# A change to a kernel

A Trainium2 kernel in raw Bass. Each change is traced through the code before it is run; then its result is given, and at the end why.

## The inputs

From the reference program:

~~~python
D_MODEL = 1024
BATCH = 1
SEQ = 256
DEPTH = 2
D_FF = 2816
N_NORMS = 6
EPS = 1e-6
HEAD_DIM = 64
CONV_CH = 512
CONV_K = 31
SWA_HQ = 8
SWA_HKV = 2
SWA_G = SWA_HQ // SWA_HKV
WINDOW = 128
BLK = 128
FOX_H = 16
AB_IN = 2 * CONV_CH + SWA_HQ * HEAD_DIM + 2 * SWA_HKV * HEAD_DIM
AB_OUT = CONV_CH + SWA_HQ * HEAD_DIM
FOX_IN = 3 * FOX_H * HEAD_DIM + FOX_H
FOX_OUT = FOX_H * HEAD_DIM
NEG = -1e30
CHUNK = 64
N_A_LAYERS = DEPTH // 2
N_B_LAYERS = DEPTH - N_A_LAYERS
A_HEADS = 8
A_DQK = D_MODEL // 16
A_DV = D_MODEL // 8
A_QK = A_HEADS * A_DQK
A_V = A_HEADS * A_DV
A_IN = 2 * A_QK + 2 * A_V + 2 * A_HEADS
B_HEADS = 16
B_DH = D_MODEL // B_HEADS
B_DIM = B_HEADS * B_DH
LEFT_CHUNKS = 8
BAND = (LEFT_CHUNKS + 1) * CHUNK
MAX_REL = 256
N_REL = 2 * MAX_REL + 1
D_FF_2 = -(-8 * D_MODEL // (3 * 256)) * 256
NEG_INIT = -1e30
_drawn_inputs = setup_inputs
def setup_inputs(seed=0):
    out = dict(first_inputs(seed))
    for name, value in second_inputs(seed + 1).items():
        if name != "x":
            out[name + "_2"] = value
    return out
def setup_inputs(seed=0):
    import zlib
    import numpy as np
    out = dict(_drawn_inputs(seed))
    spreads = {}
    factors = {'a_g_head_2': 4.106, 'b_rel_bias_2': 8.0, 'kv_norm_g_2': 5.711}
    for name, (base, spread) in spreads.items():
        noise = np.random.default_rng([zlib.crc32(name.encode()), seed]).standard_normal(out[name].shape)
        drawn = base * np.exp(spread * noise) if base else spread * noise
        out[name] = __import__('jax').numpy.asarray(drawn.astype(out[name].dtype))
    for name, factor in factors.items():
        out[name] = (out[name] * factor).astype(out[name].dtype)
    return out
~~~

## The kernel

This version passes the check below. Parts that the changes do not touch are left out, as marked.

~~~python
import itertools
from contextlib import ExitStack
import concourse.bass as bass
from concourse import mybir
F32 = mybir.dt.float32
F32R = mybir.dt.float32r
BF16 = mybir.dt.bfloat16
ALU = mybir.AluOpType
ACT = mybir.ActivationFunctionType
AX_X = mybir.AxisListType.X
P = 128
S = 256
# ... lines 13 to 19 left out
RING = 3
CH = 512
CB = CH // P
TAPS = 31
# ... lines 24 to 30 left out
SWA, FOX, MLSTM, REL = range(4)
# ... lines 32 to 38 left out
DECAYS = {"k0": (0,), "q0": (1, 2, 3)}
# ... lines 40 to 50 left out
PHASES = 4
TURNS = 8
PE_CB = 3
def plan():
# ... lines 55 to 65 left out
        for form, what, n in chunks:
# ... lines 67 to 74 left out
    mixer(SWA, [("glu", "a0", 2), ("glu", "a1", 2), ("feature", "q0", 2), ("both", "kv", 1)],
# ... lines 76 to 78 left out
    mixer(FOX, [("token", "v0", 2), ("gates", "z", 0), ("token", "v1", 2), ("sums", "c", 0),
                ("feature", "k0", 2), ("feature", "k1", 2), ("feature", "q0", 2), ("feature", "q1", 2)],
          ("norm_g", 1, 2), ("norm_g", 1, 3))
    ffn(3, ("norm_g", 1, 4), ("norm_g", 1, 5), 1)
    mixer(MLSTM, [("token", "v0", 2), ("gates", "z", 0), ("token", "o0", 2), ("sums", "c", 0),
                  ("token", "o1", 2), ("feature", "k0", 2), ("feature", "q0", 2), ("token", "v1", 2)],
          ("norm_mix_g_2", 0), None)
    ffn(4, ("norm_ffn_g_2", 0), None, 2)
    mixer(REL, [("token", "v0", 2), ("token", "v1", 2), ("feature", "k0", 2), ("feature", "k1", 2),
                ("again", ("norm_mix_g_2", 1), 0), ("feature", "q0", 2), ("feature", "q1", 2)],
# ... lines 89 to 129 left out
        at = steps.index(s) + 1
# ... lines 131 to 148 left out
def program(nc, A, out):
# ... lines 150 to 154 left out
    with ExitStack() as ctx:
        def sb(name, shape, dt=F32):
            return ctx.enter_context(nc.sbuf_tensor(name, shape, dt))
        def sem(name):
            return ctx.enter_context(nc.semaphore(name))
# ... lines 160 to 206 left out
        a_pad = sb("a_pad", [P, TAPS - 1 + S])
        xn_blocks = xn[:, :, :].rearrange("p t n -> p (t n)").rearrange("p (b n) -> p b n", n=S)
        a_late = xn_blocks[:, 0:PE_CB, :]
        acc_odd = xn_blocks[:, 3, :]
        acc = xn_blocks[:, 4:8, :]
        a_phases = mx[:, :, :].rearrange("p a b -> p (a b)")[:, 0:PE_CB * 4 * (TAPS - 1 + S)]\
            .rearrange("p (b c n) -> p b c n", b=PE_CB, c=4)
        conv_stand = [v.rearrange("p (g n) -> p g n", n=32) for v in (vt[:, 0, :], vt[:, 1, :], junk[:, :])]
        conv_phases = qs[0:TURNS, 0:2 * PE_CB, :].rearrange("p a b -> p (a b)")
        v_swa_t = kt[:, 1, :]
        v_swa = qs[:, 4, :].rearrange("p (t n) -> p t n", t=T)
        conv_rows = kt[0:TAPS + 3, 4:6, :].rearrange("p a b -> p (a b)")
        conv_cols = sb("conv_cols", [P, CB, TAPS + 3])
# ... lines 220 to 250 left out
        ps = ctx.enter_context(nc.psum_tensor("ps", [P, 8, 512], F32))
# ... lines 252 to 271 left out
        rel_landed = sem("rel_landed")
        zw_landed = sem("zw_landed")
        og_landed = sem("og_landed")
        consts_made = sem("consts_made")
        dve_step = sem("dve_step")
        act_step = sem("act_step")
        rstd_made = sem("rstd_made")
        xn_made = sem("xn_made")
        prstd_made = sem("prstd_made")
        normed_y = sem("normed_y")
        x_added = sem("x_added")
        turned = sem("turned")
        xt_hi_made = sem("xt_hi_made")
        xt_lo_made = sem("xt_lo_made")
        gu_tile0 = sem("gu_tile0")
        gu_copied = sem("gu_copied")
        gu_summed = sem("gu_summed")
        gate_scaled = sem("gate_scaled")
        up_scaled = sem("up_scaled")
        silu_made = sem("silu_made")
        hid_made = sem("hid_made")
        border_hi_half = sem("border_hi_half")
        gu_first_half = sem("gu_first_half")
        gate_first_half = sem("gate_first_half")
        up_first_half = sem("up_first_half")
        silu_first_half = sem("silu_first_half")
        hid_first_half = sem("hid_first_half")
        ht_hi_first_half = sem("ht_hi_first_half")
        ht_lo_first_half = sem("ht_lo_first_half")
        r_diag_made = sem("r_diag_made")
        r_row_turned = sem("r_row_turned")
        r_row_made = sem("r_row_made")
        y_tile0 = sem("y_tile0")
        ht_turned = sem("ht_turned")
        ht_hi_made = sem("ht_hi_made")
        ht_lo_made = sem("ht_lo_made")
        gates_made = sem("gates_made")
        proj_read = sem("proj_read")
        proj_scaled = sem("proj_scaled")
        lf_made = sem("lf_made")
        aug_made = sem("aug_made")
        z_rows_made = sem("z_rows_made")
        by_32_made = sem("by_32_made")
        lf_step = sem("lf_step")
        conv_turned = sem("conv_turned")
        a_made = sem("a_made")
        a_turned = sem("a_turned")
        a_late_made = sem("a_late_made")
        glu_gated = sem("glu_gated")
        q_copied = sem("q_copied")
        k_swa_made = sem("k_swa_made")
        v_swa_turned = sem("v_swa_turned")
        v_swa_made = sem("v_swa_made")
        conv_ready = sem("conv_ready")
        conv_stands = sem("conv_stands")
        phases_padded = sem("phases_padded")
        conv_spread = sem("conv_spread")
        conv_summed = sem("conv_summed")
        conv_made = sem("conv_made")
        mean_made = sem("mean_made")
        centered = sem("centered")
        squared = sem("squared")
        var_made = sem("var_made")
        conv_rstd = sem("conv_rstd")
        conv_normed = sem("conv_normed")
        conv_hi = sem("conv_hi")
        conv_lo = sem("conv_lo")
        scores_made = sem("scores_made")
        qk_made = sem("qk_made")
        rel_masked = sem("rel_masked")
        top_made = sem("top_made")
        prob_made = sem("prob_made")
        rmass_made = sem("rmass_made")
        prob_normed = sem("prob_normed")
        prob_turned = sem("prob_turned")
        prob_t_made = sem("prob_t_made")
        o_made = sem("o_made")
        o_hi_made = sem("o_hi_made")
        o_lo_made = sem("o_lo_made")
        hs_made = sem("hs_made")
        hs_sq = sem("hs_sq")
        hs_gated = sem("hs_gated")
        hs_rstd = sem("hs_rstd")
        stored = sem("stored")
        def rows(w, k0, n, c0, width):
            return w[k0:k0 + n * P, bass.ds(c0, width)].rearrange("(k p) c -> p k c", p=P)
        def ffn_weights(s):
            i = s["index"]
            if s["block"] == 1:
                return [A[n][i // 2, i % 2] for n in ("ffn_w_gate", "ffn_w_up", "ffn_w_down")]
            return [A[n][i - 4] for n in ("ffn_w_gate_2", "ffn_w_up_2", "ffn_w_down_2")]
        IN_W = {SWA: A["ab_w_in"][0], FOX: A["fox_w_in"][0], MLSTM: A["a_w_in_2"][0]}
        OUT_W = {SWA: A["ab_w_out"][0], FOX: A["fox_w_out"][0], MLSTM: A["a_w_out_2"][0],
                 REL: A["b_w_o_2"][0]}
        IN_COL = {(SWA, "a"): 0, (SWA, "q"): 2 * CH, (SWA, "kv"): 3 * CH,
                  (FOX, "q"): 0, (FOX, "k"): D, (FOX, "v"): 2 * D, (FOX, "z"): 3 * D,
                  (MLSTM, "q"): 0, (MLSTM, "k"): 512, (MLSTM, "v"): 1024, (MLSTM, "o"): 2048,
                  (MLSTM, "z"): 3072, (REL, "k"): 0, (REL, "v"): D, (REL, "q"): 0}
        def proj_source(s):
            m, what = s["mixer"], s["what"]
            if what in ("kv", "z"):
                return IN_W[m], IN_COL[m, what]
            part, at = what[0], int(what[1])
            w = (A["w_kv_2"] if part in "kv" else A["b_w_q_2"][0]) if m == REL else IN_W[m]
            return w, IN_COL[m, part] + (256 if part == "a" else 512) * at
        def next_splits(make):
            state = [0]
            def upto(last):
                while state[0] <= min(last, n_pieces - 1):
                    make(state[0])
                    state[0] += 1
            def skip_to(p):
                state[0] = p
# ... lines 385 to 501 left out
        def _(pool):
# ... lines 503 to 534 left out
            def weigh(m):
                piece = [s["piece"] for s in steps if s["kind"] == "mix" and s["mixer"] == m][0] + 1
                raw_piece, hi_piece, lo_piece = (v[piece % RING] for v in (raw, w_hi, w_lo))
                for u in range(PAIRS[m]):
                    h, pr = 2 * (PAIR0[m] + u), prob[u % 3]
                    pool.wait_ge(rmass_made, RMASS0[m] + u + 1)
                    for q in range(T):
                        cols = slice(P * q, P * q + P * (q + 1))
# ... lines 543 to 546 left out
                    if 2 <= u < 6:
                        part = slice(512 * (u - 2), 512 * (u - 1))
# ... lines 549 to 560 left out
            const(nc.gpsimd.memset(causal_b[:, :], 0.0))
            select(causal_b[:, :].rearrange("p (g n) -> p g n", g=3)[:, 0:3:2, :], [[0, 2], [-1, P]], 0, 1, NEG, ALU.is_ge)
            for cols, base in ((slice(0, P), 0), (slice(P, 3 * P), P)):
                const(nc.gpsimd.iota(dist[:, cols], pattern=[[-1, cols.stop - cols.start]], base=base,
                                     channel_multiplier=1, allow_small_or_imprecise_dtypes=True))
            for h in range(8):
                pool.wait_ge(consts_made, n_const)
                const(nc.gpsimd.tensor_scalar(alibi_b[:, h, :], dist[:, :], -2.0 ** -(h + 1), None, ALU.mult))
            select(alibi_b[:, :, 0:P], [[0, 8], [-1, P]], 0, 1, NEG, ALU.is_ge)
            select(alibi_b[:, :, P:3 * P], [[0, 8], [-1, S]], P, 1, NEG, ALU.is_ge)
            select(alibi_b[:, :, P:3 * P], [[0, 8], [1, S]], -1, -1, NEG, ALU.is_ge)
            const(nc.gpsimd.memset(lf[:, :, :], 0.0))
            const(nc.gpsimd.memset(ig[:, :, :], 0.0))
            const(nc.gpsimd.memset(a_pad[:, :], 0.0))
            const(nc.gpsimd.memset(conv_phases, 0.0))
            const(nc.gpsimd.memset(zw[:, :, 16:32], 0.0))
            assert n_const == N_CONST, n_const
            pool.wait_ge(raw_landed[1], 32)
            gain_load(1)
            pool.dma_start(conv_rows[0:TAPS, :], A["conv_w"][0]).then_inc(small_landed, 16)
            for n, name in enumerate(("conv_b", "conv_ln_g", "conv_ln_b")):
                pool.dma_start(conv_rows[TAPS + n:TAPS + n + 1, :], A[name]).then_inc(small_landed, 16)
            pool.dma_start(sinks[:, :], spread(A["swa_sinks"][0])).then_inc(small_landed, 16)
            pool.wait_ge(consts_made, N_CONST)
            late = A["conv_w"][0][:, (CB - PE_CB) * P:CH]
            for n in range(PHASES):
                turns = len(range(n, TAPS, PHASES))
                by_group = conv_phases[0:turns, :].rearrange("q (g s c) -> q g s c", s=PHASES, c=32)
                pool.dma_start(by_group[:, :, n, :], late[n:TAPS:PHASES, :].rearrange("q (g c) -> q g c", c=32))\
                    .then_inc(small_landed, 16)
            gate_columns(FOX)
            for u, s in enumerate(gained):
                if u + 2 < len(gained):
                    ahead = gained[u + 2]
                    if ahead.get("loads") == MLSTM:
                        pool.wait_ge(gates_made, GATES[FOX] + 1)
                        pool.wait_ge(lf_made, 1)
                        gate_columns(MLSTM)
                        pool.wait_ge(x_added, 4 * ahead["post"]["at"])
                        pool.dma_start(og_gain, spread(A["a_g_head_2"][0])).then_inc(og_landed, 16)
                    if ahead.get("loads") == REL:
                        pool.wait_ge(hs_made, T * HEADS[MLSTM])
                        table = A["b_rel_bias_2"]
                        pool.dma_start(mx[:, :, :], bass.AP(table.tensor, table.offset + MAX_REL_1 - (P - 1),
                                                            [[1, P], [N_REL, 16], [1, S]])).then_inc(rel_landed, 16)
                        pool.wait_ge(rel_landed, 16)
                        nc.gpsimd.memset(mx[0:64, :, 0:64], NEG).then_inc(rel_masked, 1)
                    gain_load(u + 2)
                    if s is last_gain[FOX]:
                        weigh(FOX)
                    if s is last_gain[REL]:
                        weigh(REL)
                    if s["kind"] == "pre" and s["to_swa"]:
# ... lines 614 to 625 stand in the diff
            def link(ins):
                nonlocal n_step
                n_step += 1
                ins.then_inc(act_step, 1)
            def linked():
                if n_step:
                    act.wait_ge(act_step, n_step)
            def hi(p, more=0, more_landed=0):
                slot = p % RING
                act.wait_ge(raw_landed[slot], landed(p) + more_landed)
                if p >= RING or not isinstance(more, int):
                    act.wait_ge(piece_used, p - RING + 1 + more)
                nc.scalar.copy(w_hi[slot][:, :], raw[slot][:, :]).then_inc(hi_made, 1)
            hi_upto, hi_skip = next_splits(hi)
            def border_hi(p, part):
                slot, cols = p % RING, slice(part * PIECE // 2, (part + 1) * PIECE // 2)
                act.wait_ge(raw_landed[slot], landed(p))
                act.wait_ge(piece_used, p - RING + 1)
                nc.scalar.copy(w_hi[slot][:, cols], raw[slot][:, cols]).then_inc(hi_made if part else border_hi_half, 1)
            def first_hi(k):
                part = slice(512 * k, 512 * (k + 1))
                act.wait_ge(first_landed[k], 32)
                nc.scalar.copy(w_hi[0][:, part], raw[0][:, part]).then_inc(first_hi_made if k < 3 else hi_made, 1)
            def root(src, ln, dst, eps_tile, made):
                linked()
                link(nc.scalar.activation(ln, src, ACT.Ln, bias=eps_tile))
                linked()
                nc.scalar.activation(dst, ln, ACT.Exp, scale=-0.5).then_inc(made, 1)
            def post_square(s, t):
                if s["g"] is None:
                    return
                if t == 0:
                    act.wait_ge(y_tile0, s["y"] + 1)
                else:
                    act.wait_ge(piece_used, s["piece"])
                linked()
                if s["at_normed"]:
                    act.wait_ge(normed_y, 4 * (s["at_normed"] - 1) + 2 * t + 2)
                link(nc.scalar.activation(junk[:, :].rearrange("p (b n) -> p b n", b=2), y_bank(t),
                                          ACT.Square, scale=D ** -0.5 / s["scale"],
                                          accum_out=pssq[:, t:t + 1]))
                eps = epst if s["scale"] == 1.0 else eps4t
                root(pssq[:, t:t + 1], plnv[:, t:t + 1], prstd[:, t:t + 1], eps[:, 0:1], prstd_made)
            def pre_square(s, t):
                if s["post"]:
                    act.wait_ge(x_added, 4 * s["post"]["at"] + 2 * t + 2)
                else:
                    for n in ((0, 1), (2,))[t]:
                        act.wait_ge(x_landed[n], 16)
                linked()
                link(nc.scalar.activation(junk[:, :], x[:, t, :], ACT.Square, scale=D ** -0.5,
                                          accum_out=ssq[:, t:t + 1]))
                root(ssq[:, t:t + 1], lnv[:, t:t + 1], rstd[:, t:t + 1], epst[:, 0:1], rstd_made)
# ... lines 679 to 831 left out
            def proj_swa(s):
                what, b0, last = s["what"], half_of(s), s["piece"] + s["n"] - 1
                if s["form"] == "glu":
                    g = int(what[1])
                    if g == 0:
                        act.wait_ge(conv_turned, 1)
                        nc.scalar.copy(conv_cols[:, :, :],
                                       ps[:, 7, 0:CB * (TAPS + 3)].rearrange("p (b n) -> p b n", b=CB))\
# ... lines 840 to 842 left out
                    else:
# ... lines 844 to 846 left out
                        nc.scalar.copy(a_late[:, 0, :], ps[:, 3, 0:S]).then_inc(a_late_made, 1)
# ... lines 848 to 858 left out
                elif what == "q0":
                    act.wait_ge(a_turned, 2)
                    nc.scalar.copy(a_late[:, 1:3, :], ps[:, 7, :].rearrange("p (b n) -> p b n", b=2))\
                        .then_inc(a_late_made, 1)
                    hi_upto(last + RING - 1)
                    act.wait_ge(piece_used, last + 1)
                    for odd in range(2):
                        r = slice(64 * odd, 64 * odd + 64)
# ... lines 867 to 875 left out
            def probs(m, u):
# ... lines 877 to 888 left out
                for e in range(2):
                    for q in range(T):
                        cols = slice(P * q, P * q + P * (q + 1))
# ... lines 892 to 925 left out
            def mix_swa(s):
# ... lines 927 to 938 left out
                twos = [slice(2 * g, 2 * g + 2) for g in range(2)]
# ... lines 940 to 949 left out
                for g, two in enumerate(twos):
                    act.wait_ge(conv_normed, g + 1)
                    for b in (2 * g, 2 * g + 1):
                        link(nc.scalar.activation(a_sq[:, b, :], a_in[:, b, :], ACT.Silu,
                                                  bias=conv_cols[:, b, TAPS + 2:TAPS + 3],
                                                  scale=conv_cols[:, b, TAPS + 1:TAPS + 2]))
# ... lines 956 to 959 left out
            def pair_squares(u):
# ... lines 961 to 974 left out
                if u % 2:
                    act.wait_ge(hs_sq, u + 1)
                    four = slice(2 * u - 2, 2 * u + 2)
# ... lines 978 to 1007 left out
        def _(dve):
# ... lines 1009 to 1021 left out
            lo_upto, lo_skip = next_splits(lo)
            def border_lo(p, part):
                slot, cols = p % RING, slice(part * PIECE // 2, (part + 1) * PIECE // 2)
# ... lines 1025 to 1029 left out
            def first_lo():
                for k in range(4):
                    part = slice(512 * k, 512 * (k + 1))
# ... lines 1033 to 1082 left out
            def turn(s, *groups):
                for g in groups:
                    t, half, bank = group_place(s, g)
                    dve.wait_ge(xt_hi_made, 4 * s["turn"] + g + 1)
                    place = (slice(None), slice(4 * half, 4 * half + 4), slice(t * P, (t + 1) * P))
                    nc.vector.tensor_tensor(xt_lo[place], ps[:, bank, :].rearrange("p (k n) -> p k n", k=4),
                                            xt_hi[place].bitcast(F32), ALU.subtract).then_inc(xt_lo_made, 1)
            def norms(s):
# ... lines 1091 to 1105 left out
                if post:
                    lo_upto(p)
# ... lines 1108 to 1115 left out
                lo_upto(p + RING - 1)
# ... lines 1117 to 1125 left out
            def ffn(s):
# ... lines 1127 to 1131 left out
                def chunk_(c, odd, more=0):
# ... lines 1133 to 1135 left out
                    for n, dst in enumerate((sg, hid)):
                        if n == 1:
                            dve.wait_ge(ht_lo_made, NC * f + c)
                        two = slice(GU_LOOP + 2 * n, GU_LOOP + 2 * n + 2)
# ... lines 1140 to 1161 left out
                    dve.wait_ge(*((silu_made, (NC + 1) * (f + 1)) if k else (silu_first_half, f + 1)))
                    dve.wait_ge(*((up_scaled, (NC - 1) * (f + 1)) if k else (up_first_half, f + 1)))
                    nc.vector.tensor_tensor(hid[:, k, :], hid[:, k, :], sg[:, k, :], ALU.mult)\
                        .then_inc(hid_made if k else hid_first_half, 1)
                    dve.wait_ge(*((ht_hi_made, NC * (f + 1)) if k else (ht_hi_first_half, f + 1)))
                    nc.vector.tensor_tensor(ht_lo[0][:, k, :], hid[:, k, :], ht_hi[0][:, k, :].bitcast(F32),
                                            ALU.subtract).then_inc(ht_lo_made if k else ht_lo_first_half, 1)
                for t in range(T):
                    dve.wait_ge(silu_made, (NC + 1) * f + t + 1)
                    nc.vector.scalar_tensor_tensor(out=hid[:, t, :], in0=ps[:, GU_BANKS[0][t], FC:2 * FC],
                                                   scalar=rstd[:, t:t + 1], in1=sg[:, t, :],
                                                   op0=ALU.mult, op1=ALU.mult).then_inc(hid_made, 1)
                diagonals()
                lo(p + 3)
                lo(p + 4)
                dve.wait_ge(ht_hi_made, NC * f + 1)
                hidden_lo(ps[:, HT_BANK, :].rearrange("p (k n) -> p k n", k=2), 0)
                lo(p + 5)
                dve.wait_ge(r_row_made, s["r"] + 1)
                chunk_(1, 1)
                with dve.Fori(2, NC - 1, 2) as c:
                    chunk_(c, 0, 3 * (c - 1))
                    chunk_(c + 1, 1, 3 * c)
                last_half(0)
                last_half(1)
                end = p + 3 * NC
                if end in borders:
                    border_lo(end, 0)
                lo_skip(end + 1)
            def taps(first, last):
                for j in range(first, last):
                    dst, tap, shifted = (acc[:, 0, :], acc_odd)[j % 2], conv_cols[:, 0, j:j + 1], a_pad[:, j:j + S]
                    if j >= 2:
                        dve.wait_ge(conv_made, j - 1)
                        ins = nc.vector.scalar_tensor_tensor(out=dst, in0=shifted, scalar=tap, in1=dst,
                                                             op0=ALU.mult, op1=ALU.add)
                    elif j == 0:
                        ins = nc.vector.tensor_scalar(dst, shifted, tap, conv_cols[:, 0, TAPS:TAPS + 1],
                                                      ALU.mult, ALU.add)
                    else:
                        ins = nc.vector.tensor_scalar(dst, shifted, tap, None, ALU.mult)
                    ins.then_inc(conv_made, 1)
                if last == TAPS:
                    dve.wait_ge(conv_made, TAPS)
                    nc.vector.tensor_tensor(acc[:, 0, :], acc[:, 0, :], acc_odd, ALU.add).then_inc(conv_made, 1)
            def proj_swa(s):
                what, b0, last = s["what"], half_of(s), s["piece"] + s["n"] - 1
                if s["form"] == "glu":
                    g = int(what[1])
                    if g == 0:
                        dve.wait_ge(rstd_made, T * (s["stat"] + 1))
                        diagonals()
                    else:
# ... lines 1215 to 1221 stand in the diff
                                                             scalar=rstd[:, t:t + 1], in1=sg[:, t, :],
# ... lines 1223 to 1228 stand in the diff
                        dve.wait_ge(conv_ready, 1)
                        n = 4 * TURNS
                        for b in range(PE_CB):
                            ins = nc.vector.tensor_tensor(
                                conv_stand[b], ps[:, 7, S + n * b:S + n * (b + 1)].unsqueeze(2).to_broadcast([P, n, 32]),
                                by_32[:, :].unsqueeze(1).to_broadcast([P, n, 32]), ALU.mult)
                        ins.then_inc(conv_stands, 1)
# ... lines 1236 to 1252 stand in the diff
                after = steps[steps.index(s) + 1]
                if after["kind"] == "again":
                    lo_upto(last + RING - 2)
                    turn(after, 0, 1)
                    lo_upto(last + RING - 1)
                    turn(after, 2, 3)
                if what == EARLY.get(m):
                    lo_upto(last)
                    for u in range(AHEAD[m]):
                        tops(m, u)
                    for u in range(AHEAD[m]):
                        normalise(m, u)
                decays = DECAYS.get(what) if m == MLSTM else None
                if decays:
                    lo_upto(last + 1)
                    for u in decays:
                        if u == 3:
                            lo_upto(last + RING - 1)
                        tops(m, u)
                if m == MLSTM and what == "v1":
                    lo_upto(last)
                    normalise(m, 0)
                    normalise(m, 1)
                    lo_upto(last + 1)
                    hs(0)
                    lo_upto(last + RING - 1)
                    hs(1)
                    gated(0)
                if s.get("first"):
                    dve.wait_ge(rstd_made, T * (s["stat"] + 1))
                    diagonals()
                if s["scaled"]:
                    lo_upto(last + (1 if what == EARLY.get(m) or decays else RING - 1))
                    blocks, at = ps[:, half_of(s):half_of(s) + 4, 0:S], 4 * int(what[1])
                    dve.wait_ge(piece_used, last + 1)
                    dve.wait_ge(r_row_made, s["r"] + 1)
                    if what[0] == "k":
                        ins = nc.vector.tensor_tensor(kt[:, at:at + 4, :], blocks, r_by(4), ALU.mult)
                    else:
                        ins = nc.vector.scalar_tensor_tensor(out=qs[:, at:at + 4, :], in0=blocks, scalar=DH ** -0.5,
                                                             in1=r_by(4), op0=ALU.mult, op1=ALU.mult)
                    ins.then_inc(proj_scaled, 1)
                if what != EARLY.get(m) and not (m == MLSTM and what == "q0"):
                    lo_upto(last + RING - (after["kind"] != "proj"))
                if form == "gates":
                    base = LF_STEPS * (m == MLSTM)
                    dve.wait_ge(*evacuated(s["chunk"] + 1))
                    dve.wait_ge(zw_landed, 32 * (1 + (m == MLSTM)))
                    for t in range(T):
                        ins = nc.vector.tensor_tensor(z[:, t, :], z[:, t, :], z_bias[:, :], ALU.add)
                    ins.then_inc(lf_step, 1)
                    dve.wait_ge(lf_step, base + 1)
                    nc.vector.scalar_tensor_tensor(out=z_neg[:, :, :], in0=z[:, :, :], scalar=-1.0, in1=z[:, :, :],
# ... lines 1306 to 1367 left out
            def tops(m, u):
# ... lines 1369 to 1371 left out
                if m == REL:
# ... lines 1373 to 1376 left out
                    for e in range(2):
                        for q in range(T):
                            cols = slice(P * q, P * q + P * (q + 1))
# ... lines 1380 to 1416 left out
            def mix(s):
# ... lines 1418 to 1431 left out
                lo_upto(p + RING)
            def mix_mlstm(s):
# ... lines 1434 to 1438 left out
                lo_upto(p + RING - 1)
# ... lines 1440 to 1442 left out
                lo_upto(p + RING)
            def mix_swa(s):
# ... lines 1445 to 1451 left out
                lo_upto(p + RING - 1)
# ... lines 1453 to 1464 left out
            def conv_block(b):
                dve.wait_ge(conv_summed, b + 1)
                at = CB - PE_CB + b
                nc.vector.tensor_scalar(acc[:, at, :], ps[:, CONV_BANKS[b], 0:S], conv_cols[:, at, TAPS:TAPS + 1],
# ... lines 1469 to 1476 left out
            def normalise(m, u):
                n, h = PAIR0[m] + u, 2 * (PAIR0[m] + u)
                two = slice(h, h + 2)
                dve.wait_ge(prob_made, n + 1)
                pr = decay[u] if m == MLSTM else prob[u % 3]
                if m == MLSTM:
                    dve.wait_ge(qk_made, u + 1)
                    for e in range(2):
                        for q in range(T):
                            cols = slice(P * q, P * q + P * (q + 1))
# ... lines 1487 to 1506 left out
                for q in range(T):
                    cols = slice(P * q, P * q + P * (q + 1))
# ... lines 1509 to 1511 left out
            twos = [slice(2 * g, 2 * g + 2) for g in range(2)]
# ... lines 1513 to 1545 left out
            for s in steps:
# ... lines 1547 to 1554 left out
                elif k == "again":
                    lo_upto(s["piece"] + RING - 1)
# ... lines 1557 to 1564 left out
                elif k == "out":
                    lo_upto(s["piece"] + 4)
        @block.tensor
        def _(pe):
# ... lines 1569 to 1587 left out
            def x_blocks(kb, t):
                place = (slice(None), kb, slice(t * P, (t + 1) * P))
# ... lines 1590 to 1602 left out
            def half_product(o, p, half, t, ends=(0, KB - 1), part=range(4)):
                w = [v[p % RING] for v in (w_hi, w_lo)]
                for k in part:
                    kb = 4 * half + k
                    cols = slice(512 * k, 512 * (k + 1))
                    ins = three(o, *x_blocks(kb, t), w[0][:, cols], w[1][:, cols], kb == ends[0], kb == ends[1])
                return ins
            def conv_weights(part):
                if part == 0:
                    pe.wait_ge(small_landed, 16 * 9)
                    for b in range(CB):
                        nc.tensor.transpose(ps[:, 7, b * (TAPS + 3):(b + 1) * (TAPS + 3)],
                                            conv_rows[:, b * P:(b + 1) * P], ident[0:TAPS + 3, 0:TAPS + 3])
                for g in ((0, 1) if part == 0 else range(2, 4 * PE_CB)):
# ... lines 1617 to 1621 left out
            def turn_glu(g, places):
                pe.wait_ge(*evacuated(g + 1))
                for b in range(2):
                    for t in range(T):
                        ins = nc.tensor.transpose(places[b][:, t * P:(t + 1) * P], hid[:, t, b * P:(b + 1) * P],
                                                  ident[:, :])
                ins.then_inc(a_turned, 1)
            def first_product(s, banks, tile0):
                p, pre = s["piece"], steps[steps.index(s) - 1]
                turn_at = 4 * s["after_turn"]
                def blocks(t, half, part, low=False, start=False, stop=False):
# ... lines 1633 to 1638 left out
                for t in range(T):
                    pe.wait_ge(xt_hi_made, turn_at + 2 * t + 1)
                    pe.wait_ge(hi_made, p + 1)
                    blocks(t, 0, 0, start=True)
                    turn(pre, 2 * t + 1)
                    split(p)
                    blocks(t, 0, 0, low=True)
                    pe.wait_ge(xt_lo_made, turn_at + 2 * t + 1)
                    ins = blocks(t, 0, 1)
# ... lines 1648 to 1651 left out
                    blocks(t, 1, 0)
# ... lines 1653 to 1657 left out
                    blocks(t, 1, 1)
                split(p + 1)
                for t in range(T):
                    ins = blocks(t, 1, 0, low=True, stop=True)
# ... lines 1662 to 1670 left out
            def opening_product(s, banks):
                pre = steps[steps.index(s) - 1]
                def blocks(t, half, part, low=False, start=False, stop=False):
# ... lines 1674 to 1682 left out
                blocks(0, 0, 0, start=True)
                turn(pre, 1)
                pe.wait_ge(xt_lo_made, 1)
                blocks(0, 0, 1)
                split(0)
                blocks(0, 0, 0, low=True)
                turn(pre, 2)
                pe.wait_ge(xt_hi_made, 3)
                blocks(1, 0, 0, start=True)
                turn(pre, 3)
                blocks(1, 0, 0, low=True)
                pe.wait_ge(xt_lo_made, 3)
                blocks(1, 0, 1).then_inc(piece_used, 1)
                pe.wait_ge(hi_made, 2)
                pe.wait_ge(xt_hi_made, 4)
                for t in range(T):
                    blocks(t, 1, 0)
                pe.wait_ge(xt_lo_made, 4)
                for t in range(T):
                    blocks(t, 1, 1)
                split(1)
                blocks(0, 1, 0, low=True, stop=True).then_inc(gu_tile0, 1)
                blocks(1, 1, 0, low=True, stop=True).then_inc(piece_used, 1)
# ... lines 1706 to 1711 left out
            def ffn(s):
                f, p = s["index"], s["piece"]
                def last_gate_up(q):
                    for half in range(2):
                        slot = (q + half) % RING
                        split(q + half)
                        for bs in ((0, 1, 2, 3),) if half == 0 else ((0, 2), (1, 3)):
                            for k in range(4):
                                kb = 4 * half + k
                                col = [slice(512 * k + b * P, 512 * k + (b + 1) * P) for b in range(4)]
# ... lines 1722 to 1728 left out
                def gate_up(q, more=0, first=False):
                    groups = ((1, 3), (0, 2)) if first else ((0, 1, 2, 3),)
                    for half in range(2):
                        slot = (q + half) % RING
                        col = lambda k, b: slice(512 * k + b * P, 512 * k + (b + 1) * P)
# ... lines 1734 to 1747 left out
                def down_block(q, k, t, odd, start=False, stop=False, between=None):
                    h = (slice(None), k, slice(t * P, (t + 1) * P))
                    col = [slice(k * D + n * 512, k * D + (n + 1) * 512) for n in range(2)]
# ... lines 1751 to 1807 left out
            def proj(s):
# ... lines 1809 to 1817 left out
                if what == "q0" and m == SWA:
                    pe.wait_ge(a_made, 1)
                    pe.wait_ge(a_late_made, 1)
                    pe.wait_ge(conv_stands, 1)
                elif what == "kv":
                    pe.wait_ge(a_late_made, 2)
                    pe.wait_ge(r_row_made, s["r"] + 1)
                if form == "gates":
                    pe.wait_ge(consts_made, N_CONST)
                    pe.wait_ge(zw_landed, 32 * (1 + (m == MLSTM)))
                    for n, (first, xs) in enumerate(itertools.product((0, 4), (xt_hi, xt_lo))):
                        for g in range(4):
                            ins = nc.tensor.matmul(ps[32 * g:32 * g + 32, Z_BANK, 0:S], zw[:, first + g, :],
                                                   xs[:, first + g, :].bitcast(F32), start=n == 0, stop=n == 3)
                    ins.then_inc(gates_made, 1)
                elif form == "sums":
                    pe.wait_ge(lf_made, 1 + (m == MLSTM))
                    last = m != MLSTM
                    for t in range(T):
                        o = ps[:, SUMS_BANK, t * P:(t + 1) * P]
                        ins = nc.tensor.matmul(o, lf[:, t, :], upper[:, :], start=True, stop=last and t == 0)
                        if t == 1:
                            ins = nc.tensor.matmul(o, lf[:, 0, :], ones[:, :], start=False, stop=last)
                        if m == MLSTM:
                            ins = nc.tensor.matmul(o, ig[:, t, :], ident[:, :], start=False, stop=True)
                    ins.then_inc(gates_made, 1)
                elif form == "both":
                    split(p)
                    slot = p % RING
                    wh, wl = (w[slot][:, :].rearrange("p (k n) -> p k n", k=KB) for w in (w_hi, w_lo))
                    for kb in range(KB):
                        ends = (kb == 0, kb == KB - 1)
                        ins = threes([(ps[:, b0 + b, 0:S], xt_hi[:, kb, :], xt_lo[:, kb, :],
                                       wh[:, kb, b * P:(b + 1) * P], wl[:, kb, b * P:(b + 1) * P], *ends)
                                      for b in range(2)], stands="w")
                    ins.then_inc(piece_used, 1)
                else:
                    if m == MLSTM and what in ("q0", "v1"):
                        pe.wait_ge(prob_made, PAIR0[m] + (1 if what == "q0" else 3))
                    for half in range(2):
                        slot = (p + half) % RING
                        split(p + half)
                        by_two = twice and half == 0
                        if twice and half == 1:
                            pe.wait_ge(xt_lo_made, 4 * (s["after_turn"] + 1))
                        for two, k in ((two, k) for two in ((0, 2) if by_two else (0,)) for k in range(4)):
                            if two and k == 0:
                                pe.wait_ge(xt_lo_made, 4 * (s["after_turn"] + 1))
                            kb = 4 * half + k
                            ends = (kb == 0, kb == KB - 1)
                            cols = slice(512 * k, 512 * (k + 1))
                            wh, wl = w_hi[slot][:, cols], w_lo[slot][:, cols]
                            if form in ("token", "glu"):
                                ins = threes([(ps[:, b0 + t, :], *x_blocks(kb, t), wh, wl, *ends)
                                              for t in range(T)])
                                if kb == 1 and steps[steps.index(s) - 1]["form"] == "gates":
                                    z_by_token(m)
                            else:
# ... lines 1876 to 1881 stand in the diff
                        if half == 0 and s.get("spread"):
# ... lines 1883 to 1890 stand in the diff
                        if half == 0 and what == EARLY.get(m):
                            pe.wait_ge(*evacuated(s["chunk"]))
                            for u in range(AHEAD[m]):
                                scores(m, u)
                        if m == MLSTM and half == 0:
                            pairs_inside(s, 0, 3)
            def pairs_inside(s, half, k):
                at = (s["what"], half, k)
                if at in (("k0", 0, 3), ("q0", 0, 3), ("v1", 0, 1)):
                    pe.wait_ge(*evacuated(s["chunk"]))
                if at == ("k0", 0, 3):
                    scores(MLSTM, 0)
                elif at == ("q0", 0, 3):
                    scores(MLSTM, 1)
                    scores(MLSTM, 2)
                elif at == ("q0", 1, 2):
                    scores(MLSTM, 3)
                elif at == ("v1", 0, 1):
                    qk(0)
                    qk(1)
                elif at == ("v1", 0, 2):
                    turn_probs(s, 0)
                elif at == ("v1", 0, 3):
                    values(MLSTM, 0)
                    turn_probs(s, 1)
# ... lines 1916 to 1923 stand in the diff
                    for c in range(4):
                        at = PHASES * q
                        ins = nc.tensor.matmul(ps[32 * c:32 * c + 32, CONV_BANKS[b], 0:S],
                                               conv_stand[b][:, TURNS * c + q, :], a_phases[:, b, c, at:at + S],
                                               start=q == 0, stop=q == TURNS - 1)
                ins.then_inc(conv_summed, 1)
            def mix_swa(s):
                o, q, half = s["out"], s["out"]["piece"], out_half(s["out"], 0)
                pe.wait_ge(k_swa_made, 1)
                scores(SWA, 0)
                scores(SWA, 1)
                pe.wait_ge(*evacuated(chunks_before(s)))
                for t in range(T):
                    ins = nc.tensor.transpose(ps[:, V_SWA_BANK, t * P:(t + 1) * P], v_swa_t[:, t * P:(t + 1) * P],
                                              ident[:, :])
                ins.then_inc(v_swa_turned, 1)
                conv_block(0)
                turn_probs(s, 0)
                scores(SWA, 2)
                conv_block(1)
                turn_probs(s, 1)
                scores(SWA, 3)
                conv_block(2)
                pe.wait_ge(conv_made, TAPS + 1 + 2)
                values(SWA, 0)
                turn_probs(s, 2)
                pe.wait_ge(conv_made, TAPS + 1 + 3)
                values(SWA, 1)
                over_channels(acc, MEAN_BANK).then_inc(mean_made, 1)
                turn_probs(s, 3)
                values(SWA, 2)
                values(SWA, 3)
                pe.wait_ge(o_lo_made, O_PAIR0[SWA] + 2)
                split(q)
                for t in range(T):
                    half_product(ps[:, 2 * t, :], q, half, t, (4 * half, None), range(2))
                pe.wait_ge(squared, 2)
                over_channels(a_sq, VAR_BANK).then_inc(var_made, 1)
                pe.wait_ge(o_lo_made, O_PAIR0[SWA] + PAIRS[SWA])
                for t in range(T):
                    ins = half_product(ps[:, 2 * t, :], q, half, t, (None, None), range(2, 4))
                ins.then_inc(piece_used, 1)
                pe.wait_ge(conv_rstd, 1)
                out_piece(o, 1)
            rows = [slice(64 * e, 64 * e + 64) for e in range(2)]
            def products(q, k, banks, start, stop):
                for c, qt, key in SEGMENTS:
                    for e in range(2):
                        ins = nc.tensor.matmul(ps[:, banks + e, c:c + P], q[rows[e], qt * P:(qt + 1) * P],
                                 k[rows[e], key * P:(key + 1) * P], start=start,
                                 stop=stop and (start or c == 2 * P))
                return ins
            def qk(u):
# ... lines 1977 to 2181 left out
~~~

## The check

Each version is built for the chip and then run in the instruction-level simulator with its race detector on. The run must end, and the outputs must be finite and agree with the reference within bounds. A version can fail by a data race, a semaphore race, a deadlock, NaN or inf, wrong values, a read of memory that it has not written, or a refusal by the build. The simulator fills memory that was never written with NaN and refuses most reads of bytes that still belong to an earlier tile.

## Change 1, to the kernel above

~~~diff
--- before.py
+++ after.py
@@ -614,12 +614,13 @@
                         for pad in (slice(0, TAPS - 1), slice(S + TAPS - PHASES, S + TAPS - 1)):
                             nc.gpsimd.memset(a_phases[:, :, :, pad], 0.0).then_inc(phases_padded, 1)
                         pool.wait_ge(phases_padded, 2)
-                        pool.wait_ge(a_late_made, 2)
-                        for c in range(4):
-                            for n in range(PHASES):
-                                at = TAPS - 1 - n
-                                pool.dma_start(a_phases[32 * n:32 * n + 32, :, c, at:at + S],
-                                               a_late[32 * c:32 * c + 32, :, :]).then_inc(conv_spread, 16)
+                        for made, blocks in ((1, slice(0, 1)), (2, slice(1, PE_CB))):
+                            pool.wait_ge(a_late_made, made)
+                            for c in range(4):
+                                for n in range(PHASES):
+                                    at = TAPS - 1 - n
+                                    pool.dma_start(a_phases[32 * n:32 * n + 32, blocks, c, at:at + S],
+                                                   a_late[32 * c:32 * c + 32, blocks, :]).then_inc(conv_spread, 16)
         @block.scalar
         def _(act):
             n_step = 0
@@ -1215,7 +1216,7 @@
                         dve.wait_ge(a_turned, 1)
                         nc.vector.tensor_copy(a_pad[:, TAPS - 1:], ps[:, 2, 0:S]).then_inc(a_made, 1)
                         dve.wait_ge(a_made, 1)
-                        taps(0, 12)
+                        taps(0, 5)
                     dve.wait_ge(glu_gated, g + 1)
                     for t in range(T):
                         ins = nc.vector.scalar_tensor_tensor(out=hid[:, t, :], in0=ps[:, b0 + t, 0:FC],
@@ -1223,6 +1224,8 @@
                                                              op0=ALU.mult, op1=ALU.mult)
                     ins.then_inc(proj_scaled, 1)
                     lo_upto(last + RING - 1)
+                    if g:
+                        taps(5, 12)
                     if g == 0:
                         dve.wait_ge(consts_made, N_CONST)
                         dve.wait_ge(by_32_made, 1)
@@ -1236,17 +1239,16 @@
                     lo_upto(last + RING)
                 elif what == "q0":
                     taps(12, TAPS)
-                    lo_upto(last + RING - 1)
                     dve.wait_ge(q_copied, 1)
                     dve.wait_ge(r_row_made, s["r"] + 1)
                     nc.vector.tensor_tensor(qs[:, 0:4, :], qs[:, 0:4, :], r_by(4), ALU.mult).then_inc(proj_scaled, 1)
-                    lo_upto(last + RING)
                 else:
                     dve.wait_ge(piece_used, last + 1)
                     nc.vector.tensor_tensor(kt[:, 0, :], ps[:, b0, 0:S], r_row[:, :], ALU.mult)\
                         .then_inc(k_swa_made, 1)
                     nc.vector.tensor_tensor(v_swa_t, ps[:, b0 + 1, 0:S], r_row[:, :], ALU.mult)\
                         .then_inc(proj_scaled, 1)
+                    lo_upto(last + RING - 1)
             def proj(s):
                 m, form, what = s["mixer"], s["form"], s["what"]
                 last = s["piece"] + s["n"] - 1
@@ -1876,6 +1878,8 @@
                                 ins = threes([(ps[:, b0 + b, 0:S], xt_hi[:, kb, :], xt_lo[:, kb, :],
                                                wh[:, b * P:(b + 1) * P], wl[:, b * P:(b + 1) * P], *ends)
                                               for b in range(two, two + 2 if by_two else 4)], stands="w")
+                            if m == SWA and what == "q0" and (half, k) == (0, 1):
+                                turn_glu(1, (ps[:, 7, 0:S], ps[:, 7, S:2 * S]))
                             if m == MLSTM and (half, k) != (0, 3):
                                 pairs_inside(s, half, k)
                         ins.then_inc(piece_used, 1)
@@ -1883,8 +1887,6 @@
                             rows_of_root(s, b0 + 2)
                         if half == 0 and what == "a1":
                             turn_glu(0, (ps[:, 2, 0:S], ps[:, 3, 0:S]))
-                        if half == 0 and what == "q0" and m == SWA:
-                            turn_glu(1, (ps[:, 7, 0:S], ps[:, 7, S:2 * S]))
                         if half == 0 and after["kind"] == "again":
                             pe.wait_ge(*evacuated(s["chunk"]))
                             turn(after, 0, 1, 2, 3)
@@ -1916,8 +1918,8 @@
                 elif at == ("v1", 1, 0):
                     values(MLSTM, 1)
             def conv_block(b):
-                if b == 0:
-                    pe.wait_ge(conv_spread, 16 * 4 * PHASES)
+                if b < 2:
+                    pe.wait_ge(conv_spread, 16 * 4 * PHASES * (b + 1))
                 if b == 2:
                     pe.wait_ge(conv_made, TAPS + 1 + 1)
                 for q in range(TURNS):
~~~

### Trace

1. The diff, hunk by hunk.
- Pool: the spread of `a_late` into `a_phases` is split into block 0 after `a_late_made` 1 and blocks 1:3 after `a_late_made` 2. All DMAs increment `conv_spread`.
- DVE a1: `taps(0, 12)` becomes `taps(0, 5)`.
- DVE a1: `taps(5, 12)` is added after `lo_upto(last + RING - 1)`, under `if g`.
- DVE q0 loses two `lo_upto` calls; kv gains `lo_upto(last + RING - 1)`.
- PE q0: `turn_glu(1, ...)` into bank 7 moves from the end of half 0 to half 0, k = 1.
- PE `conv_block`: waits `conv_spread` 256 for b = 0 and 512 for b = 1.

2. Counts and shapes of the spread. Each pass issues 4 x 4 = 16 DMAs at 16 each, so 256 per pass and 512 in all. First trip: c = 0, n = 0, at = 30, destination `a_phases[0:32, 0:1, 0, 30:286]`, source `a_late[0:32, 0:1, :]`, both 32 x 1 x 256. Middle trip: blocks 1:3, c = 0, n = 2, at = 28, columns 28:284, partitions 64:96, 32 x 2 x 256. Last trip: c = 3, n = 3, at = 27, columns 27:283 of 286, partitions 96:128. `PE_CB` is 3, so 0:1 and 1:3 cover the three blocks once. Shapes and bounds close.

3. Are the sources written? ACT copies `a_late[:, 0, :]` with `.then_inc(a_late_made, 1)`, then at q0 copies `a_late[:, 1:3, :]` with the second increment. The first comes from one ACT instruction and the second from a later one on the same engine, after `act.wait_ge(a_turned, 2)`. PE raises `a_turned` to 2 in q0, and PE enters q0 only after `pe.wait_ge(a_late_made, 1)`. So the value 1 can only mean block 0. This source read closes.

4. Padding writes by the Pool are complete before the DMAs: `pool.wait_ge(phases_padded, 2)` stands before both passes. The DMA columns of a pass overlap pad columns, but the memsets are finished by then. The two passes touch different blocks, so they do not write each other's bytes.

5. Tap split. The tap range on a1 is 0..4, then 5..11, then q0 runs `taps(12, TAPS)`. Each j >= 2 waits `conv_made` j - 1: tap 5 waits 4, tap 11 waits 10, tap 12 waits 11. All 31 taps run once and in order, and the final sum makes 32 = TAPS + 1. Between taps 4 and 5 stand the `hid` writes and lo splits, which do not touch `acc` or `acc_odd` (blocks 4 and 3 of `xn`). The even/odd chain is kept: tap 5 reads the odd accumulator of tap 3, which the wait for 4 covers. Closed.

6. Do the removed lo calls starve PE? With SWA pieces numbered 0-1 a0, 2-3 a1, 4-5 q0, 6 kv, the a1 branch ends in `lo_upto(last + RING)` = 6. That already gives kv its low part. The q0 calls asked for 7 and 8; kv now asks `lo_upto(6 + 2)` = 8 after `proj_scaled`. PE needs 7 first at `split(q)` in `mix_swa`. The kv scaling itself waits `piece_used` 7, which PE meets without piece 7's low part. The work of PE before `split(q)` uses scores, transposes and conv blocks, fed by `k_swa_made` and `proj_scaled`, both issued before the delayed lo. No cycle appears. The body of `lo` is left out, but its ring order is that of `upto`, which keeps a monotone count.

7. `turn_glu(1)` moved inside half 0. It waits `evacuated(2)`, which is DVE's second `proj_scaled`, issued in a1 after `taps(0, 5)` and `glu_gated` 2; none needs q0. It writes bank 7. Is bank 7 still read? The columns read by `conv_stand` are over because q0 starts with `pe.wait_ge(conv_stands, 1)`; the ACT read of `conv_cols` precedes the first `a_late` copy on ACT. PE increments `a_turned` to 2 at the transpose itself, and ACT reads only after that. q0's accumulation was open across this call before as well, and the call sat within the same half, so the bank set is not altered. Can the condition `(half, k) == (0, 1)` fire twice? Only with `by_two`, which needs `twice`, whose definition is left out; q0 of SWA follows a1 and no "again" step. This place closes on the printed lines.

8. Next, the wait of PE: `if b < 2: pe.wait_ge(conv_spread, 16 * 4 * PHASES * (b + 1))`. For b = 0 the value is 256, for b = 1 it is 512, for b = 2 none, covered by 512. The total of 512 at b = 1 requires everything, so blocks 1 and 2 are safe.

9. Does 256 mean that the first pass has landed? Pool issues 16 DMAs of pass 1, then waits only `a_late_made` 2, then issues pass 2 on the same semaphore. No `pool.wait_ge(conv_spread, 256)` stands between. So on a schedule where pass 1 has a laggard, say its last DMA at 8 of 16 with the sum 248, the first 8 engine increments of pass 2 lift it to 256. PE then starts matmuls on `a_phases[:, 0, c, ...]` while the bytes of c = 3, n = 3 are missing.

10. Could queue order close it? The Trainium skill's DMA page says that nothing orders DMAs across the 16 engines, that completion is not FIFO per issuing engine, and that two DMAs in flight sharing one semaphore can pass an intermediate wait early. It asks for the full count of the transfers concerned. Same issue from the Pool gives no help.

11. Could another chain order pass 1 before pass 2? Pass 2 is released by `a_late_made` 2, from ACT, from PE's `turn_glu(1)` and from DVE's `hid`. None of these waits on `conv_spread`. Could PE reach the 256 wait before pass 2 is issued? PE passes kv with `pe.wait_ge(a_late_made, 2)`, the very event that releases pass 2, so both sets may be in flight at the wait. In the earlier version the only wait was for the total 256, where no foreign increment existed.

12. Weighing. Shapes, taps, lo order and bank 7 close. The open place is `conv_spread` >= 256 in `conv_block(0)`: different increments can meet it on every program trace, whatever the timings. The consequence is an unordered read of `a_phases` block 0, but the fault met first is the ambiguous semaphore wait. The forecast is a semaphore race.

Verdict before the run: it fails with a semaphore race (chance of passing: 8 in 100).

### Result

The version failed with a semaphore race.

~~~text
SemaphoreRace: PE (I-5490) waits for semaphore $175 conv_spread >= 256, which can be met by Pool (I-737) (incremented it to 16), Pool (I-738) (incremented it to 32), Pool (I-739) (incremented it to 48), Pool (I-740) (incremented it to 64), Pool (I-741) (incremented it to 80), Pool (I-742) (incremented it to 96), Pool (I-743) (incremented it to 112), Pool (I-744) (incremented it to 128), Pool (I-745) (incremented it to 144), Pool (I-746) (incremented it to 160), Pool (I-747) (incremented it to 176), Pool (I-748) (incremented it to 192), Pool (I-749) (incremented it to 208), Pool (I-750) (incremented it to 224), Pool (I-751) (incremented it to 240), Pool (I-752) (incremented it to 256) and also by Pool (I-754) (incremented it to 272), Pool (I-755) (incremented it to 288), Pool (I-756) (incremented it to 304), Pool (I-757) (incremented it to 320), Pool (I-758) (incremented it to 336), Pool 
~~~

## Trying a fix

Step 9 found it: PE's conv_spread >= 256 in conv_block(0) counts Pool I-737 to I-752, yet pass 2 (I-754 onward, 272 and up; message cut) can supply increments. Pass 2 must be issued after pass 1 lands; a Pool wait supplies this without another semaphore.

~~~diff
--- before.py
+++ after.py
@@ -617,4 +617,6 @@
                         for made, blocks in ((1, slice(0, 1)), (2, slice(1, PE_CB))):
                             pool.wait_ge(a_late_made, made)
+                            if made == 2:
+                                pool.wait_ge(conv_spread, 16 * 4 * PHASES)
                             for c in range(4):
                                 for n in range(PHASES):
~~~

Pool now passes 256 only after all sixteen DMAs of block 0 have landed, so every pass 2 increment is ordered after those that PE's wait counts. The total stays 512, and block 0 depends on nothing from pass 2, so no cycle forms. The residual risk is a fault hidden behind this one, in the earlier turn_glu(1), in the moved lo splits, or in a left-out reader of conv_spread. A pass is expected. Chance of passing: 87 in 100.

The patched version passed the check.

The run confirms that the added Pool wait clears the semaphore race; the patched version was not run on a chip. The wait cures the fault but orders more than needed, and gives up the overlap of the two groups of DMAs. "Pass 2 must be issued after pass 1 lands" is too strong: a semaphore for each group would also do. The moved `turn_glu(1)` and `lo_upto` were not tested alone.

## Why change 1 failed

A wait for an intermediate count is safe from an increment outside it when that increment is ordered after the wait, or after the increments that the wait counts. Here neither held. The message names the second group's increments as ones that can meet the wait, and the Trainium skill's DMA page warns that two DMAs in flight on one semaphore can satisfy an intermediate wait early. The older kernel had one group and one wait for its total. A chip could be harmed: PE could multiply block 0 of `a_phases` before it has landed. That schedule was not run.

The trace in hindsight. The forecast was right. Step 9 decided it; steps 10 and 11 excluded queue order and another chain, and these three hold. Recounted: 256 per group, 512 in all, 248 + 8 = 256, taps 0 to 30 once each with `conv_made` at 32 after their final sum (the conv blocks raise it further), columns 27:283 of 286. Step 6 guessed the piece numbers, since most of the plan is left out; only their offsets are supported. It also named too few feeders of the work before `split(q)`: PE waits there for `conv_made` at `TAPS + 1 + 1` up to `TAPS + 1 + 3` and for `o_lo_made` as well, and DVE raises `conv_made` past 32 in its conv blocks, after the delayed `lo_upto`. Step 7 took `evacuated(2)` as the second `proj_scaled` and relied on the undefined `twice`; both rest on left-out lines. Step 12 went too far with "whatever the timings": where the first group lands before the second is issued, only the first group's increments meet the wait. The race is that nothing enforces this. The patched version keeps the moved `turn_glu(1)`, the split taps and the later `lo_upto`, so its pass shows that the check finds no fault in them together, though not that the guessed numbers are right.

To carry over. When one batch of DMAs is split into two groups that are waited for separately, check that the second group cannot be issued before the first has landed or before the first wait is met, or that each group has its own semaphore; otherwise an intermediate value does not show that the first group landed.
